# Two transformer blocks: latent and windowed attention, gated linear attention, MLPs

A Trainium2 kernel in Tile, and a series of changes to it. Each change is traced through the code, then its result is given.

The kernel runs two blocks on 256 tokens of width 2048, held transposed as 16 chunks of 128 features in `hT`. Most projections stream their weights in K tiles of four chunks through `w_parts`, where ScalarE and VectorE split them into `hi` and `lo`, and TensorE sums the products of high and low parts in PSUM banks from `psb` (5 slots) and `pss` (3 slots). The channel gain of a norm before a projection of `hT` is either put into `hT` or folded into the weight rows by `fold`, and its row factor is in most cases applied later. Attention heads and other small work are Python generators held by `Side`, which are stepped between weight parts. Tiles take slots of tagged pools at their first write, and waits generated from the recorded reads and writes order engines and DMAs.

## The inputs

The reference program's inputs, by name, type and shape:

~~~text
x: float32 [1, 256, 2048]
positions: int32 [1, 256]
norm_attn_pre: float32 [1, 2048]
norm_attn_post: float32 [1, 2048]
w_in: float32 [1, 2048, 4160]
q_latent_norm: float32 [1, 512]
kv_latent_norm: float32 [1, 512]
w_uq: float32 [1, 512, 1536]
w_ukv: float32 [1, 512, 2048]
w_out: float32 [1, 2048, 2048]
norm_mlp_pre: float32 [1, 2048]
norm_mlp_post: float32 [1, 2048]
w_up: float32 [1, 2048, 8192]
w_down: float32 [1, 8192, 2048]
norm1_g_2: float32 [1, 2048]
w_in_2: float32 [1, 2048, 4640]
attn_q_norm_g_2: float32 [1, 128]
attn_k_norm_g_2: float32 [1, 128]
attn_sink_2: float32 [1, 8]
gla_wa2_fwd_2: float32 [1, 16, 512]
gla_ba_fwd_2: float32 [1, 512]
gla_wa2_bwd_2: float32 [1, 16, 512]
gla_ba_bwd_2: float32 [1, 512]
gla_out_norm_g_2: float32 [1, 256]
w_out_2: float32 [1, 2048, 2048]
norm2_g_2: float32 [1, 2048]
w_up_2: float32 [1, 2048, 11264]
conv_w_2: float32 [1, 3, 11264]
conv_b_2: float32 [1, 11264]
w_down_2: float32 [1, 5632, 2048]
~~~

## The kernel

This version passes the check below. Parts that the changes do not touch are left out, as marked.

~~~python
import math
from contextlib import ExitStack
import numpy as np
import concourse.bass as bass
import concourse.tile as tile
from concourse import mybir
from concourse._compat import with_exitstack
F32 = mybir.dt.float32
F32R = mybir.dt.float32r
BF16 = mybir.dt.bfloat16
I32 = mybir.dt.int32
AF = mybir.ActivationFunctionType
ALU = mybir.AluOpType
AX = mybir.AxisListType
PSUM = bass.MemoryType.PSUM
P = 128
T = 256
D = 2048
NC = 16
EPS = 1e-6
NEG = -1e30
G_PRE1, G_CQ, G_CKV, G_PRE2, G_PRE3, G_PRE4, G_BAF, G_BAB, G_CW, G_CB = (
    0, 16, 20, 24, 40, 56, 72, 76, 80, 80 + 264)
G_N = 80 + 352
A_DM, A_DC, A_CM, A_PERM, A_IROW, A_ICOL = 0, 384, 768, 1152, 1280, 1312
A_N = 1313
B_WM, B_COS, B_SIN = 0, 512, 768
B_N = 1024
def _constants():
    i = np.arange(P)[:, None]
    j = np.arange(P)[None, :]
    def causal(f):
        return np.concatenate([f(i, j), f(i + P, j), f(i + P, j + P)], axis=1)
    def count(t, s):
        d = t - s
        c = (d >= 0) & (d <= 128)
        c = c.astype(np.float32) + ((d >= 0) & (d % 4 == 0)) + ((d >= 0) & (d % 16 == 0))
        return c.astype(np.float32)
# ... lines 39 to 51 left out
    irow = np.tile(np.concatenate([inv16, inv16])[None, :], (P, 1))
# ... lines 53 to 65 left out
    cb = np.concatenate(wm + cos + sin, axis=1).astype(np.float32)
    same = (i // 64) == (j // 64)
    mf = (same & (i <= j)).astype(np.int32)
    mb = (same & (i > j)).astype(np.int32)
    cm = np.concatenate([mf, mb], axis=1).astype(np.int32)
    return np.eye(P, dtype=np.float32), ca, cb, cm
WIDTH, RATE1, RATE2 = 2, 2, 2
@with_exitstack
def tile_two_blocks(ctx: ExitStack, tc: tile.TileContext, a: dict, out: bass.AP):
    nc = tc.nc
    wraw = ctx.enter_context(tc.tile_pool(name="wraw", bufs=3))
    whl = ctx.enter_context(tc.tile_pool(name="whl", bufs=6))
    big = ctx.enter_context(tc.tile_pool(name="big", bufs=12))
    cst = ctx.enter_context(tc.tile_pool(name="cst", bufs=1))
    scr = ctx.enter_context(tc.tile_pool(name="scr", bufs=2))
    sml = ctx.enter_context(tc.tile_pool(name="sml", bufs=4))
    psb = ctx.enter_context(tc.tile_pool(name="psb", bufs=5, space=PSUM))
    drm = ctx.enter_context(tc.tile_pool(name="drm", bufs=1, space=bass.MemoryType.DRAM))
    pss = ctx.enter_context(tc.tile_pool(name="pss", bufs=3, space=PSUM))
    def slot(shape, dt, name):
        return big.tile(shape, dt, tag="s8", name=name)
    def scratch(shape, name, dt=F32):
        return scr.tile(shape, dt, tag="t2", name=name, bufs=10)
    def junk():
        return scr.tile([P, 512], BF16, tag="junk", name="junk", bufs=2)
    def col(n, name):
        return sml.tile([P, n], F32, tag="col", name=name, bufs=24)
    def bankb(name):
        return psb.tile([P, 512], F32, tag="b", name=name)
    def banks(name):
        return pss.tile([P, 512], F32, tag="s", name=name)
    def mm(ps, lhsT, rhs, start, stop):
        nc.tensor.matmul(ps, lhsT, rhs, start=start, stop=stop, skip_group_check=True)
    def flip(ps, src, start):
        nc.tensor.matmul(ps, src, ident, start=start, stop=True, is_transpose=True, skip_group_check=True)
    def bcast_rows(src, n):
        return bass.AP(tensor=src.tensor, offset=src.offset, ap=[[0, P], [1, n]])
    ident = cst.tile([P, P], F32, tag="ident", name="ident")
    gains = cst.tile([P, G_N], F32, tag="gains", name="gains")
    mhalf = cst.tile([P, 4], F32, tag="mhalf", name="mhalf")
    hpi = cst.tile([P, 1], F32, tag="hpi", name="hpi")
    one = cst.tile([P, 1], F32, tag="one", name="one")
    nc.sync.dma_start(gains[:, :G_PRE2], a["gains"][:, :G_PRE2])
    nc.vector.memset(mhalf, -0.5)
    nc.vector.memset(one, 1.0)
    nc.vector.memset(hpi, math.pi / 2)
    nc.scalar.activation(junk()[:, :1], one, AF.Square)
    class Side:
        def __init__(self):
            self.todo, self.rate = [], 0
        def add(self, key, gen):
            self.todo.append((key, gen))
        def step(self):
            for i in range(min(WIDTH, len(self.todo))):
                try:
                    next(self.todo[i][1])
                except StopIteration:
                    del self.todo[i]
                    return
        def tick(self):
            for _ in range(self.rate):
                if self.todo:
                    self.step()
        def flush(self, keys=None):
            while any(keys is None or k in keys for k, _ in self.todo):
                self.step()
    side = Side()
    def split(hi, lo, src):
        nc.scalar.copy(hi, src)
        return nc.vector.tensor_sub(lo, src, hi.bitcast(F32))
    def rstd(ss, n, width):
        v = col(n, "v")
        nc.vector.tensor_scalar(v, ss, 1.0 / width, EPS, op0=ALU.mult, op1=ALU.add)
        r = col(n, "r")
        nc.gpsimd.tensor_tensor(r, v, mhalf[:, :n], op=ALU.pow)
        return r
    def token_sum(ps, parts, start, stop):
        n = len(parts)
        for tb in range(2):
            for i, q in enumerate(parts):
                mm(ps[:, tb:tb + 1], q[:, tb * P:(tb + 1) * P], one, start and tb == 0 and i == 0,
                   stop and i == n - 1)
    def new_T(n, name):
        tiles = [slot([P, 4, 2, T], F32R, f"{name}{j}") for j in range((n + 3) // 4)]
        return tiles
    def hl(tiles, c):
        t = tiles[c // 4]
        return t[:, c % 4, 0, :], t[:, c % 4, 1, :]
    def hl2(tiles, c):
        return tiles[c // 4][:, c % 4].rearrange("p a t -> p (a t)")
    def spread(r):
        ps = banks("spr")
        for tb in range(2):
            mm(ps[:, tb * P:(tb + 1) * P], r[:, tb:tb + 1].to_broadcast([P, P]), ident, tb == 0, True)
        return ps[:, :T]
    def gain(g):
        return gains[:, g:g + 1]
    def scaled_split(hi, lo, src, g):
        nc.scalar.activation(hi, src, AF.Copy, scale=g)
        return nc.vector.scalar_tensor_tensor(lo, src, g, hi.bitcast(F32), op0=ALU.mult, op1=ALU.subtract)
    def w_parts(nk, n, loads, pieces=1, first=False, fold=None):
        raw = wraw.tile([P, nk, n], F32, tag="raw", name="raw")
        q = nk // pieces
        for i in range(pieces):
            if first:
                fetch_xT(i, 1)
            for o, m, src in loads:
                nc.sync.dma_start(raw[:, i * q:(i + 1) * q, o:o + m],
                                  src[i * q * P:(i + 1) * q * P].rearrange("(k p) n -> p k n", p=P))
        h = nk // max(2, pieces)
        for i in range(nk // h):
            if first:
                split_xT(i)
            hi = whl.tile([P, h, n], F32R, tag="hi", name="whi")
            lo = whl.tile([P, h, n], F32R, tag="lo", name="wlo")
            r = raw[:, i * h:(i + 1) * h]
            if fold is None:
                split(hi, lo, r)
            else:
                for k in range(h):
                    scaled_split(hi[:, k], lo[:, k], r[:, k], gain(fold + i * h + k))
            yield [(i * h + k, hi[:, k], lo[:, k]) for k in range(h)]
            side.tick()
    def stream(xT, ks, loads_of, ktile=4, before=None, pieces=1, both=False, fold=None):
        nk = len(ks)
        for k0 in range(0, nk, ktile):
            kk = min(ktile, nk - k0)
            if before is not None:
                before(k0)
            for part in w_parts(kk, *loads_of(ks[k0], kk),
                                pieces=pieces if k0 == 0 else 2 if pieces > 1 and k0 == ktile else 1,
                                first=pieces > 1 and k0 == 0, fold=None if fold is None else fold + k0):
                yield [(k0 + k == 0, k0 + k == nk - 1, *hl(xT, ks[k0 + k]),
                        *([hl2(xT, ks[k0 + k])] if both else []), wh, wl) for k, wh, wl in part]
    def rows_mm(ps, tb, part, n=512):
        s = slice(tb * P, (tb + 1) * P)
        o = ps[tb][:, :n]
        for first, last, xh, xl, wh, wl in part:
            mm(o, xh[:, s], wh, first, False)
            mm(o, xh[:, s], wl, False, False)
            mm(o, xl[:, s], wh, False, last)
    def proj_b(xT, ks, loads_of, evac, n=512, before=None, fold=None):
        ps = [bankb(f"pb{tb}") for tb in range(2)]
        for part in stream(xT, ks, loads_of, before=before, fold=fold):
            for e in part:
                for tb in range(2):
                    rows_mm(ps, tb, [e], n)
        for tb in range(2):
            evac(tb, ps[tb])
    TRAIL = LEAD = 8
    def proj_last(xT, ks, loads_of, evac, done0=None, mid=None, before=None):
        ps = [bankb(f"pb{tb}") for tb in range(2)]
        held, k = [], 0
        for part in stream(xT, ks, loads_of, before=before):
            if k < len(ks) - TRAIL:
                for e in part:
                    for tb in range(2):
                        rows_mm(ps, tb, [e])
            else:
                rows_mm(ps, 0, part)
                held.append(part)
            k += len(part)
        evac(0, ps[0])
        if done0:
            done0()
        for i, part in enumerate(held):
            if i == len(held) - 1 and mid:
                mid()
            rows_mm(ps, 1, part)
        evac(1, ps[1])
    def proj_first(xT, ks, loads_of, flips, evac, n=512, fold=None):
        ps = [bankb(f"pb{tb}") for tb in range(2)]
        parts = stream(xT, ks, loads_of, fold=fold)
        got = [next(parts), next(parts)]
        flips(0, 1)
        rows_mm(ps, 0, got[0], n)
        got.append(next(parts))
        flips(0, 2)
        rows_mm(ps, 0, got[1], n)
        got.append(next(parts))
        flips(0, 3)
        rows_mm(ps, 0, got[2], n)
        flips(1, 0)
        rows_mm(ps, 0, got[3], n)
        flips(1, 1)
        rows_mm(ps, 1, got[0], n)
        rows_mm(ps, 1, got[1], n)
        flips(1, 2)
        rows_mm(ps, 1, got[2], n)
        flips(1, 3)
        rows_mm(ps, 1, got[3], n)
        for part in parts:
            for e in part:
                for tb in range(2):
                    rows_mm(ps, tb, [e], n)
        for tb in range(2):
            evac(tb, ps[tb])
    def flipper(hT, src_of):
        def flips(tb, j):
            ps = banks("fl")
            src = src_of(tb, j)
            for i in range(4):
                flip(ps[:, i * P:(i + 1) * P], src[:, i * P:(i + 1) * P], i == 0)
            hi = hT[j][:, :, 0, tb * P:(tb + 1) * P]
            lo = hT[j][:, :, 1, tb * P:(tb + 1) * P]
            pv = ps.rearrange("p (c t) -> p c t", t=P)
            split(hi, lo, pv)
        return flips
    def col4(j):
        return slice(j * 512, (j + 1) * 512)
    def mean_of(ss, n, pre, extra=None):
        t = col(1, "mt")
        nc.vector.reduce_sum(t, ss[:, :n], axis=AX.X)
        if extra is None:
            nc.vector.tensor_scalar(pre, t, 1.0 / D, EPS, op0=ALU.mult, op1=ALU.add)
        else:
            nc.vector.scalar_tensor_tensor(pre, t, 1.0 / D, extra, op0=ALU.mult, op1=ALU.add)
    def last_rstd(ss, pre):
        v = col(1, "lv")
        nc.vector.scalar_tensor_tensor(v, ss, 1.0 / D, pre, op0=ALU.mult, op1=ALU.add)
        r = col(1, "lr")
        nc.gpsimd.tensor_tensor(r, v, mhalf[:, :1], op=ALU.pow)
        return r
    def sum_squares(src, res):
        ss = col(2, "ssq")
        for tb in range(2):
            s4 = col(4, "ss4")
            for j in range(4):
                nc.scalar.activation(junk(), src[tb][:, col4(j)], AF.Square, accum_out=s4[:, j:j + 1])
                yield
            nc.vector.reduce_sum(ss[:, tb:tb + 1], s4, axis=AX.X)
            yield
        res.append(rstd(ss, 2, D))
    def proj_a(xT, ks, loads_of, evac, n=512, ktile=4, before=None, pieces=1, fold=None):
        ps = [bankb(f"pa{b}") for b in range(n // 256)]
        def body(part):
            for m in range(n // P):
                o = ps[m // 2][:, (m % 2) * T:(m % 2) * T + T]
                c = slice(m * P, (m + 1) * P)
                for first, last, xh, xl, wh, wl in part:
                    mm(o, wh[:, c], xh, first and m % 2 == 0, False)
                    mm(o, wh[:, c], xl, False, False)
                    mm(o, wl[:, c], xh, False, last)
        for part in stream(xT, ks, loads_of, ktile, before, pieces, fold=fold):
            body(part)
        evac(ps)
    turn = [0]
    def proj_m(xT, ks, loads_of, evac, fold=None):
        turn[0] ^= 1
        ps = [banks(f"pm{b}") if turn[0] and b < 3 else bankb(f"pm{b}") for b in range(4)]
        for part in stream(xT, ks, loads_of, both=True, fold=fold):
            for m in range(4):
                c = slice(m * P, (m + 1) * P)
                for first, last, xh, xl, xb, wh, wl in part:
                    mm(ps[m], wh[:, c], xb, first, last)
                    mm(ps[m][:, T:], wl[:, c], xh, False, last)
        for m in range(4):
            evac(m, ps[m][:, :T], ps[m][:, T:])
    def cols_of(w, c0, n=512):
        return lambda k, kk: (n, [(0, n, w[k * P:(k + kk) * P, c0:c0 + n])])
    def evac_hl(dst, c, ps):
        hi, lo = hl(dst, c)
        nc.scalar.copy(hi, ps)
        nc.vector.tensor_sub(lo, ps, hi.bitcast(F32))
    hT = new_T(NC, "hT")
    xT = [slot([P, 8, T], F32, f"xT{j}") for j in range(2)]
    def chunk(tiles, c, n=1):
        t = tiles[c // 8]
        return t[:, c % 8] if n == 1 else t[:, c % 8:c % 8 + n]
    def fetch_xT(k, n):
        nc.sync.dma_start(chunk(xT, k, n), a["xt"][k * P:(k + n) * P, :].rearrange("(k p) t -> p k t", p=P)
                          if n > 1 else a["xt"][k * P:(k + 1) * P, :])
    def split_xT(k):
        scaled_split(*hl(hT, k), chunk(xT, k), gain(G_PRE1 + k))
    def load_xT(k0):
        if k0 == 0:
            return
        for k in range(k0, k0 + 4, 2):
            fetch_xT(k, 2)
        for k in range(k0, k0 + 4):
            split_xT(k)
    def square_stats(src, width, res):
        sq = [slot([P, 8, T], F32, f"sq{j}") for j in range(2)]
        for j in range(2):
            for i in range(4):
                h = slice(2 * i, 2 * i + 2)
                nc.scalar.activation(sq[j][:, h], src[j][:, h], AF.Square)
                yield
        for i in range(2):
            h = slice(4 * i, 4 * i + 4)
            nc.vector.tensor_add(sq[0][:, h], sq[0][:, h], sq[1][:, h])
            yield
# ... lines 358 to 367 left out
    ca = cst.tile([P, A_N], F32, tag="cc", name="ca")
    trig = cst.tile([P, 2, T + 32], F32, tag="rot", name="trig")
# ... lines 370 to 411 left out
    w_in = a["w_in"]
    def before_first(k0):
        load_xT(k0)
        if k0 == 12:
            nc.sync.dma_start(ident, a["ident"])
            nc.sync.dma_start(ca, a["ca"])
            side.add("r1", square_stats(xT, D, r1))
            side.add("tables", load_tables())
    def latent(c0, g0, name, **kw):
        dst = new_T(4, name)
        rs = []
        def evac(ps):
            sq = [scratch([P, 2, T], "lsq") for _ in range(2)]
            for c in range(4):
                src = ps[c // 2][:, (c % 2) * T:(c % 2) * T + T]
                scaled_split(*hl(dst, c), src, gain(g0 + c))
                nc.scalar.activation(sq[c // 2][:, c % 2], src, AF.Square)
            nc.vector.tensor_add(sq[0], sq[0], sq[1])
            nc.vector.tensor_add(sq[0][:, 0], sq[0][:, 0], sq[0][:, 1])
            rs.append(sq[0])
        def total():
            pst = banks("lst")
            token_sum(pst, [rs[0][:, 0]], True, True)
            ss = col(2, "lss")
            nc.vector.tensor_copy(ss, pst[:, 0:2])
            return ss
        proj_a(hT, range(NC), cols_of(w_in, c0), evac, **kw)
        return dst, total
    def latent_rstd(ss):
        t = col(2, "lt")
        nc.vector.scalar_tensor_tensor(t, r1[0], 1.0 / 512, r1[0], op0=ALU.mult, op1=ALU.mult)
        nc.vector.tensor_mul(t, t, ss)
        r = rstd(t, 2, 1.0)
        nc.vector.tensor_mul(r, r, r1[0])
        return r
# ... lines 447 to 464 left out
    raw = wraw.tile([P, NC, 64], F32, tag="raw", name="raw")
    nc.sync.dma_start(raw, w_in[:, 4096:4160].rearrange("(k p) n -> p k n", p=P))
    ps = bankb("kr")
    for i in range(2):
        hi = whl.tile([P, 8, P], F32R, tag="hi", name="whi")
        lo = whl.tile([P, 8, P], F32R, tag="lo", name="wlo")
# ... lines 471 to 489 left out
    for pr in range(4):
        raw = wraw.tile([P, 4, 2, 192], F32, tag="raw", name="raw")
# ... lines 492 to 494 left out
        for i in range(2):
            hi = whl.tile([P, 2, 384], F32R, tag="hi", name="whi")
            lo = whl.tile([P, 2, 384], F32R, tag="lo", name="wlo")
# ... lines 498 to 519 left out
    mixes = {}
    def mix_for(chunk):
        j = chunk // 4
        if j not in mixes:
            mixes[j] = new_T(4, f"mix{j}_")
        return mixes[j]
    def attend(qT, kT, extra, v_of, scale, mask, cnt, chunk):
        ps = banks("sc")
        for i, (o, q0, nk) in enumerate(((0, 0, P), (P, P, T))):
# ... lines 529 to 572 left out
    def mla(h):
        return attend(qn[:, h, :], kn[:, h, :], (qrT[h // 2], krz[h % 2]),
                      lambda tb: vb[:, tb, h * P:(h + 1) * P], rq,
                      ca[:, A_CM:A_CM + 384], None, 8 + h)
# ... lines 577 to 606 left out
    def rope_heads(tb, ps, dst):
# ... lines 608 to 612 left out
        t1 = scr.tile([P, 4, 2, 16], F32, tag="rt", name="rt1", bufs=4)
        t2 = scr.tile([P, 4, 2, 16], F32, tag="rt", name="rt2", bufs=4)
# ... lines 615 to 618 left out
    def heads_T(nat, nh, dst_of):
        for h0 in range(0, nh, 2):
            ps = banks("hT")
            for h in range(2):
                for tb in range(2):
                    flip(ps[:, h * T + tb * P:h * T + (tb + 1) * P],
                         nat[tb][:, (h0 + h) * P:(h0 + h + 1) * P], h == 0 and tb == 0)
            nc.scalar.copy(dst_of(h0), ps.rearrange("p (h t) -> p h t", t=T))
    for nm in ("q", "k"):
        qkT[nm] = slot([P, 8, T], F32, f"a_{nm}T")
    def proj_qk(nm, c0, blk):
        nat = {}
        def evac(tb, ps):
            nat[tb] = scratch([P, 512], "nat")
            rope_heads(tb, ps, nat[tb])
# ... lines 634 to 639 left out
    def dswa(h):
        return attend(qkT["q"][:, h, :], qkT["k"][:, h, :], None,
                      lambda tb: va[:, tb, h * P:(h + 1) * P], P ** -0.5,
                      ca[:, A_DM:A_DM + 384], ca[:, A_DC:A_DC + 384], h)
# ... lines 644 to 655 left out
    MK = [8, 9, 10, 11, 12, 13, 14, 15, 0, 1, 2, 3, 4, 5, 6, 7]
    mix = [None] * 4
    def need(k0):
        side.flush(MK[k0:k0 + 4])
        for j in mixes:
            mix[j] = mixes[j][0]
    def bank3(ps):
        return ps.rearrange("p (m t) -> p m t", t=T)
    class Post:
        def __init__(self, xN, yg, ss, pre):
            self.xN, self.yg, self.ss, self.pre = xN, yg, ss, pre
        def chain(self, tb):
            r = last_rstd(self.ss[tb][:, 3:4], self.pre[tb])
            for j in range(4):
                x = self.xN[tb][:, col4(j)]
                nc.vector.scalar_tensor_tensor(x, self.yg[tb][:, col4(j)], r, x, op0=ALU.mult, op1=ALU.add)
        def src(self, tb, j):
            return self.xN[tb][:, col4(j)]
    def sums():
        return [col(4, f"ss{tb}") for tb in range(2)], [col(1, f"pre{tb}") for tb in range(2)]
# ... lines 676 to 680 left out
        def evac(tb, ps):
            nc.scalar.activation(junk(), ps, AF.Square, accum_out=ss[tb][:, g:g + 1])
            nc.vector.tensor_mul(yg[tb][:, col4(g)], ps, gp[:, col4(g)])
            if g == 2:
                mean_of(ss[tb], 3, pre[tb])
# ... lines 686 to 692 left out
    SB = 16
    ss, pre = sums()
    for sb in range(64 // SB):
# ... lines 696 to 707 left out
        for g in range(SB // 4):
            def evac(m, main, cross):
                uf = scratch([P, T], "uf")
                t = scratch([P, T], "rl")
                nc.scalar.copy(t, cross)
                nc.vector.tensor_add(t, main, t)
                nc.vector.scalar_tensor_tensor(uf, t, 0.0, t, op0=ALU.max, op1=ALU.mult)
                split(*hl(u, 4 * g + m), uf)
            cols = cols_of(a["w_up"], (sb * SB + g * 4) * P)
            if sb == 0 and g == 0:
                uN = {}
                def evac_rows(tb, ps):
                    t = scratch([P, 512], "rl")
                    uN[tb] = scratch([P, 512], "un")
                    nc.scalar.activation(t, ps, AF.Relu)
                    nc.vector.scalar_tensor_tensor(uN[tb], ps, 0.0, t, op0=ALU.max, op1=ALU.mult)
                def flip_rows():
                    f = flipper(u, lambda tb, j: uN[tb])
                    for tb in range(2):
                        f(tb, 0)
                        yield
                proj_first(hT, range(NC), cols, flips, evac_rows, fold=G_PRE2)
                side.rate = 1
                side.add("r2", sum_squares(xN, r2))
                side.add("u", flip_rows())
            else:
                proj_m(hT, range(NC), cols, evac, fold=G_PRE2)
        if sb == 0:
            side.flush(["u"])
        if end:
            hT = new_T(NC, "hT")
            post = Post(xN, acc, ss, pre)
            flips = flipper(hT, post.src)
        for g in range(4):
            def evac(tb, ps):
                o = acc[tb][:, col4(g)]
                if sb == 0:
                    nc.scalar.copy(o, ps)
                    return
                nc.vector.tensor_add(o, ps, o)
                if end:
                    nc.scalar.activation(junk(), o, AF.Square, accum_out=ss[tb][:, g:g + 1])
                    nc.vector.tensor_mul(o, o, gp[:, col4(g)])
                    if g == 2:
                        mean_of(ss[tb], 3, pre[tb], e4[:, tb:tb + 1])
            cols = lambda k, kk: (512, [(0, 512, a["w_down"][(sb * SB + k) * P:(sb * SB + k + kk) * P, col4(g)])])
            if end and g == 3:
                proj_last(u, range(SB), cols, evac, lambda: post.chain(0), lambda: flips(0, 0))
                post.chain(1)
            else:
                proj_b(u, range(SB), cols, evac)
    r3 = []
    cb_t = cst.tile([P, B_N], F32, tag="cc", name="cb_t")
    nc.sync.dma_start(cb_t, a["cb"])
    cm_t = cst.tile([P, 2 * P], I32, tag="cm", name="cm_t")
    nc.sync.dma_start(cm_t, a["cm"])
    rows = cst.tile([P, 128 + 128 + 256 + 8], F32, tag="rows", name="rows")
    gq, gk, go, snk = rows[:, 0:128], rows[:, 128:256], rows[:, 256:512], rows[:, 512:520]
    for dst, nm, n in ((gq, "attn_q_norm_g_2", 128), (gk, "attn_k_norm_g_2", 128),
                       (go, "gla_out_norm_g_2", 256), (snk, "attn_sink_2", 8)):
        nc.sync.dma_start(dst, bcast_rows(a[nm], n))
    misc = slot([P, 2, 4, T], F32, "misc")
    wa2 = misc[0:32, 1].rearrange("p (d h) t -> p d (h t)", d=2)
    nc.vector.memset(misc[0:32, 1], 0.0)
    nc.sync.dma_start(wa2[0:16, 0, :], a["gla_wa2_fwd_2"])
    nc.sync.dma_start(wa2[16:32, 1, :], a["gla_wa2_bwd_2"])
    def swapped(t):
        v = t.rearrange("p (a b) -> p a b", b=64)
        return v[:, ::-1, :]
    rts = cst.tile([P, 2, 2, 2, P], F32, tag="rot", name="rts")
    rt = {}
    for i, (nm, g) in enumerate((("q", gq), ("k", gk))):
        rt[nm] = rts[:, i]
        for tb in range(2):
            nc.vector.tensor_mul(rt[nm][:, 0, tb, :], cb_t[:, B_COS + tb * P:B_COS + (tb + 1) * P], g)
            nc.vector.tensor_mul(rt[nm][:, 1, tb, :].rearrange("p (a b) -> p a b", b=64),
                                 cb_t[:, B_SIN + tb * P:B_SIN + (tb + 1) * P].rearrange("p (a b) -> p a b", b=64),
                                 swapped(g))
    w_in2 = a["w_in_2"]
    vg = slot([P, 2, 1024], F32, "vg")
    x2 = drm.tile([T, D], F32, name="x2")
    vg0 = {}
    proj_first(hT, range(NC), cols_of(w_in2, 2560), flips, vg0.__setitem__, fold=G_PRE3)
    side.rate = 1
    side.add("r3", sum_squares(xN, r3))
    for tb in range(2):
        nc.sync.dma_start(x2[tb * P:(tb + 1) * P, :], xN[tb])
    side.flush(["r3"])
    r3q = col(2, "r3q")
    nc.vector.scalar_tensor_tensor(r3q, r3[0], 1.0 / P, r3[0], op0=ALU.mult, op1=ALU.mult)
    r3row = scratch([P, T], "r3row")
    nc.scalar.copy(r3row, spread(r3[0]))
    r3 = [r3[0][:, tb:tb + 1] for tb in range(2)]
    for tb in range(2):
        nc.scalar.activation(vg[:, tb, 0:512], vg0[tb], AF.Copy, scale=r3[tb])
    def norm_rope(nm, tb, src, nh, dst):
        n = nh * P
# ... lines 805 to 830 left out
    qkg = slot([P, 2, 4, T], F32, "qkg")
    def kg_evac(ps):
        for b in range(2):
            nc.vector.tensor_mul(qkg[:, 1, 2 * b:2 * b + 2, :], bank3(ps[b]),
                                 r3row.unsqueeze(1).to_broadcast([P, 2, T]))
# ... lines 836 to 840 left out
    kan = {tb: scratch([P, 512], "kan") for tb in range(2)}
    pst = [bankb("ka0"), bankb("ka1"), bankb("kb0"), bankb("kb1")]
    psq = [bankb("qg0"), banks("qg1")]
    side.rate = 1
    for k0 in range(0, NC, 4):
        rows_ = slice(k0 * P, (k0 + 4) * P)
        for n, loads in ((272, [(0, 272, w_in2[rows_, 1024:1296])]),
                         (272, [(0, 240, w_in2[rows_, 1296:1536]), (240, 32, w_in2[rows_, 4608:4640])]),
                         (512, [(0, 512, w_in2[rows_, 1536:2048])])):
            for part in w_parts(4, n, loads, fold=G_PRE3 + k0):
                part = [(k0 + k == 0, k0 + k == NC - 1, *hl(hT, k0 + k), wh, wl) for k, wh, wl in part]
                if n == 512:
                    for m in range(4):
                        o = psq[m // 2][:, (m % 2) * T:(m % 2) * T + T]
                        c = slice(m * P, (m + 1) * P)
                        for first, last, xh, xl, wh, wl in part:
                            mm(o, wh[:, c], xh, first and m % 2 == 0, False)
                            mm(o, wh[:, c], xl, False, False)
                            mm(o, wl[:, c], xh, False, last)
                    continue
                half = 0 if len(loads) == 1 else 1
                for first, last, xh, xl, wh, wl in part:
                    for tb in range(2):
                        o = pst[2 * half + tb][:, :272]
                        s = slice(tb * P, (tb + 1) * P)
                        mm(o, xh[:, s], wh, first, False)
                        mm(o, xh[:, s], wl, False, False)
                        mm(o, xl[:, s], wh, False, last)
    for b in range(2):
        nc.scalar.copy(qkg[:, 0, 2 * b:2 * b + 2, :], bank3(psq[b]))
# ... lines 871 to 876 left out
    def k_heads():
        for tb in range(2):
            yield from norm_rope("k", tb, pst[tb][:, :256], 2, kan[tb][:, :256])
            yield
        heads_T(kan, 2, lambda h0: kaT)
        ready.append("k")
# ... lines 883 to 890 left out
    def decay():
        for h in range(4):
            ps = banks("z")
            for d in range(2):
                mm(ps[:, d * T:(d + 1) * T], wa2[:, d, h * P:(h + 1) * P], lrT, d == 0, True)
            for d, g0 in ((0, G_BAF), (1, G_BAB)):
                ba = gains[:, g0 + h:g0 + h + 1]
                nc.scalar.activation(az[:, h, d, :], ps[:, d * T:(d + 1) * T], AF.Abs, bias=ba)
                yield
                nc.vector.tensor_scalar(zz[:, h, d, :], ps[:, d * T:(d + 1) * T], ba, 0.0, op0=ALU.add, op1=ALU.min)
        azf = az.rearrange("p h d t -> p (h d t)")
        zzf = zz.rearrange("p h d t -> p (h d t)")
        yield
        pieces = [slice(i * 512, (i + 1) * 512) for i in range(4)]
        for s in pieces:
            ins = nc.scalar.activation(azf[:, s], azf[:, s], AF.Exp, scale=-1.0)
            yield
        for s in pieces:
            with tc.issue_after(ins.ins):
                nc.scalar.activation(azf[:, s], azf[:, s], AF.Ln, bias=one)
            yield
            nc.vector.tensor_sub(zzf[:, s], zzf[:, s], azf[:, s])
        ready.append("z")
    side.rate = RATE2
    side.add("z", decay())
    proj_a(hT, range(NC), cols_of(w_in2, 2048), kg_evac, fold=G_PRE3)
    sm64 = misc[:, 0]
    nc.vector.memset(sm64, 1.0)
    nc.vector.memset(sm64[:, 0, 0:T:64], 0.0)
    nc.vector.memset(sm64[:, 1, 63:T:64], 0.0)
    nc.vector.memset(sm64[:, 2, 0:T:128], 0.0)
    nc.vector.memset(sm64[:, 3, 127:T:128], 0.0)
    att = slot([P, 4, 512], F32, "att")
    IG = 1.0 / 16.0
# ... lines 925 to 994 left out
    def window(h):
        g = h // 4
        while f"q{g}" not in ready or "k" not in ready:
            yield
        ps = banks("wsc")
        for tb in range(2):
            mm(ps[:, tb * T:(tb + 1) * T], qaT[:, h, tb * P:(tb + 1) * P], kaT[:, g, :], tb == 0, True)
        s = scratch([P, 512], "ws")
        nc.vector.scalar_tensor_tensor(s, ps, P ** -0.5, cb_t[:, B_WM:B_WM + 512], op0=ALU.mult, op1=ALU.add)
        yield
        m = col(2, "wm")
        nc.vector.reduce_max(m, s.rearrange("p (b n) -> p b n", b=2), axis=AX.X)
        nm = col(2, "wnm")
        nc.vector.tensor_scalar(nm, m, snk[:, h:h + 1], -1.0, op0=ALU.max, op1=ALU.mult)
        yield
        e = scratch([P, 512], "we")
        sm = col(2, "wsm")
        es = col(2, "wes")
        nc.scalar.activation(es, nm, AF.Exp, bias=snk[:, h:h + 1])
        for tb in range(2):
            r = slice(tb * T, (tb + 1) * T)
            nc.scalar.activation(e[:, r], s[:, r], AF.Exp, bias=nm[:, tb:tb + 1], accum_out=sm[:, tb:tb + 1])
        yield
        rs = col(2, "wrs")
        nc.vector.tensor_add(sm, sm, es)
        nc.vector.reciprocal(rs, sm)
        for tb in range(2):
            r = slice(tb * T, (tb + 1) * T)
            nc.vector.tensor_scalar(e[:, r], e[:, r], rs[:, tb:tb + 1], None, op0=ALU.mult)
        yield
        pt = banks("wpt")
        for sb in range(2):
            for tb in range(2):
                flip(pt[:, sb * T + tb * P:sb * T + (tb + 1) * P],
                     e[:, tb * T + sb * P:tb * T + (sb + 1) * P], sb == 0 and tb == 0)
        yield
        pT = scratch([P, 512], "wpT")
        nc.scalar.copy(pT, pt)
        yield
        po = banks("wpo")
        for sb in range(2):
            mm(po[:, :T], vw[:, sb, g * P:(g + 1) * P], pT[:, sb * T:(sb + 1) * T], sb == 0, sb == 1)
        yield
        evac_hl(mix_for(h), h % 4, po[:, :T])
    for blk in range(2):
        def q_heads(blk, src):
            nat = {}
            for tb in range(2):
                nat[tb] = scratch([P, 512], "nat")
                yield from norm_rope("q", tb, src[tb], 4, nat[tb])
                yield
            heads_T(nat, 4, lambda h0: qaT[:, blk * 4 + h0:blk * 4 + h0 + 2, :])
            ready.append(f"q{blk}")
        src = {}
        proj_b(hT, range(NC), cols_of(w_in2, blk * 512), src.__setitem__, fold=G_PRE3)
        side.add(f"q{blk}", q_heads(blk, src))
        for h in range(4):
            side.add(4 * blk + h, window(4 * blk + h))
    sg = slot([P, 2, 1024], F32, "sg")
    for blk in range(2):
        def evac(tb, ps):
            o = sg[:, tb, blk * 512:(blk + 1) * 512]
            nc.scalar.activation(o, ps, AF.Silu, scale=r3[tb])
            o = o.rearrange("p (h e) -> p h e", e=T)
            nc.vector.tensor_mul(o, o, go.unsqueeze(1).to_broadcast([P, 2, T]))
        proj_b(hT, range(NC), cols_of(w_in2, 3584 + blk * 512), evac, fold=G_PRE3)
    def gla_out(h):
        po = banks("gpo")
        for tb in range(2):
            for sb in range(2):
                mm(po[:, tb * T:(tb + 1) * T], att[:, h, sb * T + tb * P:sb * T + (tb + 1) * P],
                   vg[:, sb, h * 256:(h + 1) * 256], tb == 0 and sb == 0, sb == 1)
        yield
        ss = col(2, "gss")
        for tb in range(2):
            nc.scalar.activation(junk()[:, :T], po[:, tb * T:(tb + 1) * T], AF.Square, accum_out=ss[:, tb:tb + 1])
        yield
        r = rstd(ss, 2, T)
        yield
        og = scratch([P, 2, T], "og")
        for tb in range(2):
            nc.vector.scalar_tensor_tensor(og[:, tb, :], po[:, tb * T:(tb + 1) * T], r[:, tb:tb + 1],
                                           sg[:, tb, h * 256:(h + 1) * 256], op0=ALU.mult, op1=ALU.mult)
        yield
        ps = banks("ogT")
        for c in range(2):
            for tb in range(2):
                flip(ps[:, c * T + tb * P:c * T + (tb + 1) * P], og[:, tb, c * P:(c + 1) * P],
                     c == 0 and tb == 0)
        yield
        mt = mix_for(8 + 2 * h)[0]
        c0 = 2 * (h % 2)
        pv = ps.rearrange("p (c t) -> p c t", t=T)
        nc.scalar.copy(mt[:, c0:c0 + 2, 0, :], pv)
        nc.vector.tensor_sub(mt[:, c0:c0 + 2, 1, :], pv, mt[:, c0:c0 + 2, 0, :].bitcast(F32))
    xN = [slot([P, D], F32, f"xm{tb}") for tb in range(2)]
    for tb in range(2):
        nc.sync.dma_start(xN[tb], x2[tb * P:(tb + 1) * P, :])
    side.flush([f"g{h}" for h in range(4)])
    for h in range(2):
        side.add(8 + h, gla_out(h))
    proj_b(hT, range(NC), cols_of(w_in2, 3072),
           lambda tb, ps: nc.scalar.activation(vg[:, tb, 512:1024], ps, AF.Copy, scale=r3[tb]), fold=G_PRE3)
    for h in range(2, 4):
        side.add(8 + h, gla_out(h))
    MK = list(range(NC))
    def need(k0):
        side.flush([k for k in MK[k0:k0 + 4] if k < 8] + [8 + (k - 8) // 2 for k in MK[k0:k0 + 4] if k >= 8])
        for j in mixes:
            mix[j] = mixes[j][0]
    ss, pre = sums()
    hT = new_T(NC, "hT")
    z = {}
    def chain4(tb):
        r = last_rstd(ss[tb][:, 3:4], pre[tb])
        for j in range(4):
            z[tb, j] = scratch([P, 512], "z")
            nc.vector.tensor_scalar(z[tb, j], xN[tb][:, col4(j)], r, None, op0=ALU.mult)
    flips = flipper(hT, lambda tb, j: z[tb, j])
    for g in range(4):
        def evac(tb, ps):
            o = xN[tb][:, col4(g)]
            nc.vector.tensor_add(o, ps, o)
            nc.scalar.activation(junk(), o, AF.Square, accum_out=ss[tb][:, g:g + 1])
            if g == 2:
                mean_of(ss[tb], 3, pre[tb])
        if g < 3:
            proj_b(mix, MK, cols_of(a["w_out_2"], g * 512), evac, before=need)
        else:
            side.rate = 0
            proj_last(mix, MK, cols_of(a["w_out_2"], g * 512), evac, lambda: chain4(0), lambda: flips(0, 0))
            chain4(1)
    DF = 5632
    def conv(ps, cc, dst):
        w = [gains[:, G_CW + i * 88 + cc:G_CW + i * 88 + cc + 1] for i in range(3)]
        b = gains[:, G_CB + cc:G_CB + cc + 1]
        nc.scalar.activation(dst, ps, AF.Identity, bias=b, scale=w[1])
        nc.vector.scalar_tensor_tensor(dst[:, 1:T], ps[:, 0:T - 1], w[0], dst[:, 1:T], op0=ALU.mult, op1=ALU.add)
        nc.vector.scalar_tensor_tensor(dst[:, 0:T - 1], ps[:, 1:T], w[2], dst[:, 0:T - 1], op0=ALU.mult, op1=ALU.add)
    c0 = 0
    for sbn in (16, 16, 12):
        u = new_T(sbn, "u2")
        last = c0 + sbn == 44
        for g in range(sbn // 2):
            gv = {}
            f0 = (c0 + 2 * g) * P
            def loads(k, kk):
                r = slice(k * P, (k + kk) * P)
                return 512, [(0, T, a["w_up_2"][r, f0:f0 + T]), (T, T, a["w_up_2"][r, DF + f0:DF + f0 + T])]
            def gate(m, main, u=u, gv=gv, g=g, c0=c0):
                val, c = m // 2, m % 2
                if c == 0:
# ... lines 1147 to 1154 left out
                nc.vector.tensor_mul(t, gv[0], t)
                hi = u[g // 2][:, 2 * (g % 2):2 * (g % 2) + 2, 0, :]
                lo = u[g // 2][:, 2 * (g % 2):2 * (g % 2) + 2, 1, :]
                split(hi, lo, t.rearrange("p (m t) -> p m t", t=T))
            def evac(m, main, cross):
                us = scratch([P, T], "us")
                nc.scalar.copy(us, cross)
                nc.vector.tensor_add(us, main, us)
                gate(m, us)
            if c0 + g == 0:
                uN = {}
                def evac_rows(tb, ps):
                    uN[tb] = scratch([P, 512], "un")
                    nc.scalar.copy(uN[tb], ps)
                def flip_rows(gate=gate):
                    for b in range(2):
                        ps = banks("fu")
                        for m in range(2):
                            for tb in range(2):
                                flip(ps[:, m * T + tb * P:m * T + (tb + 1) * P],
                                     uN[tb][:, (2 * b + m) * P:(2 * b + m + 1) * P], m == 0 and tb == 0)
                        yield
                        for m in range(2):
                            gate(2 * b + m, ps[:, m * T:(m + 1) * T])
                            yield
                proj_first(hT, range(NC), loads, flips, evac_rows, fold=G_PRE4)
                side.rate = 1
                side.add("u", flip_rows())
            else:
                proj_m(hT, range(NC), loads, evac, fold=G_PRE4)
        side.flush()
        for g in range(4):
            def evac(tb, ps):
                o = xN[tb][:, col4(g)]
                for i in range(2 if last and g == 3 else 1):
                    n = 256 if last and g == 3 else 512
                    s = slice(i * n, (i + 1) * n)
                    nc.vector.tensor_add(o[:, s], ps[:, s], o[:, s])
                    if last:
                        nc.sync.dma_start(out[tb * P:(tb + 1) * P, g * 512 + i * n:g * 512 + (i + 1) * n], o[:, s])
# ... lines 1195 to 1200 left out
_WEIGHTS = ("w_in", "w_uq", "w_ukv", "w_out", "w_up", "w_down", "w_in_2", "w_out_2", "w_up_2", "w_down_2",
            "gla_wa2_fwd_2", "gla_wa2_bwd_2")
_ROWS = ("attn_q_norm_g_2", "attn_k_norm_g_2", "gla_out_norm_g_2",
         "attn_sink_2", "norm_attn_post", "norm_mlp_post")
_COLS = ("norm_attn_pre", "q_latent_norm", "kv_latent_norm", "norm_mlp_pre", "norm1_g_2", "norm2_g_2",
         "gla_ba_fwd_2", "gla_ba_bwd_2", "conv_w_2", "conv_b_2")
def kernel(**inputs):
# ... lines 1208 to 1222 left out
    for name, v in arrays.items():
        feed[f"in_{name}"] = v
        aps[name] = nc.dram_tensor(f"in_{name}", v.shape, mybir.dt.from_np(v.dtype), kind="ExternalInput").ap()
    out = nc.dram_tensor("out_0", (T, D), F32, kind="ExternalOutput").ap()
# ... lines 1227 to 1231 left out
~~~

## The check

Each version is built for the chip and then run in the instruction-level simulator with its race detector on. The run must end, and the outputs must be finite and agree with the reference within bounds. A version can fail by a data race (a PSUM bank conflict among them), a semaphore race, a deadlock, NaN or inf, wrong values, a read of memory that it has not written, or a refusal by the build. The simulator fills memory that was never written with NaN and refuses most reads of bytes that still belong to an earlier tile. Tile gives a tile its slot at its first write; tiles of one tag take their slots in the order in which the code first writes them, while other ready work may be reordered; a deadlock over slots is found when the kernel is built.

## Change 1, to the kernel above

~~~diff
--- before.py
+++ after.py
@@ -105,7 +105,11 @@
     mhalf = cst.tile([P, 4], F32, tag="mhalf", name="mhalf")
     hpi = cst.tile([P, 1], F32, tag="hpi", name="hpi")
     one = cst.tile([P, 1], F32, tag="one", name="one")
-    nc.sync.dma_start(gains[:, :G_PRE2], a["gains"][:, :G_PRE2])
+    warm = junk()
+    nc.vector.memset(warm, 0.0)
+    ps = bankb("warm")
+    for i in range(7):
+        mm(ps, warm[:, :P], warm, True, True)
     nc.vector.memset(mhalf, -0.5)
     nc.vector.memset(one, 1.0)
     nc.vector.memset(hpi, math.pi / 2)
@@ -169,6 +173,8 @@
         for i in range(pieces):
             if first:
                 fetch_xT(i, 1)
+                if i == 0:
+                    nc.scalar.dma_start(gains[:, :G_PRE2], a["gains"][:, :G_PRE2])
             for o, m, src in loads:
                 nc.sync.dma_start(raw[:, i * q:(i + 1) * q, o:o + m],
                                   src[i * q * P:(i + 1) * q * P].rearrange("(k p) n -> p k n", p=P))
@@ -260,7 +266,7 @@
                     rows_mm(ps, tb, [e], n)
         for tb in range(2):
             evac(tb, ps[tb])
-    def flipper(hT, src_of):
+    def flipper(hT, src_of, g0=None):
         def flips(tb, j):
             ps = banks("fl")
             src = src_of(tb, j)
@@ -269,7 +275,11 @@
             hi = hT[j][:, :, 0, tb * P:(tb + 1) * P]
             lo = hT[j][:, :, 1, tb * P:(tb + 1) * P]
             pv = ps.rearrange("p (c t) -> p c t", t=P)
-            split(hi, lo, pv)
+            if g0 is None:
+                split(hi, lo, pv)
+            else:
+                for i in range(4):
+                    scaled_split(hi[:, i], lo[:, i], pv[:, i], gain(g0 + 4 * j + i))
         return flips
     def col4(j):
         return slice(j * 512, (j + 1) * 512)
@@ -296,7 +306,7 @@
             nc.vector.reduce_sum(ss[:, tb:tb + 1], s4, axis=AX.X)
             yield
         res.append(rstd(ss, 2, D))
-    def proj_a(xT, ks, loads_of, evac, n=512, ktile=4, before=None, pieces=1, fold=None):
+    def proj_a(xT, ks, loads_of, evac, n=512, ktile=4, before=None, pieces=1):
         ps = [bankb(f"pa{b}") for b in range(n // 256)]
         def body(part):
             for m in range(n // P):
@@ -306,7 +316,7 @@
                     mm(o, wh[:, c], xh, first and m % 2 == 0, False)
                     mm(o, wh[:, c], xl, False, False)
                     mm(o, wl[:, c], xh, False, last)
-        for part in stream(xT, ks, loads_of, ktile, before, pieces, fold=fold):
+        for part in stream(xT, ks, loads_of, ktile, before, pieces):
             body(part)
         evac(ps)
     turn = [0]
@@ -737,7 +747,7 @@
         if end:
             hT = new_T(NC, "hT")
             post = Post(xN, acc, ss, pre)
-            flips = flipper(hT, post.src)
+            flips = flipper(hT, post.src, G_PRE3)
         for g in range(4):
             def evac(tb, ps):
                 o = acc[tb][:, col4(g)]
@@ -787,7 +797,7 @@
     vg = slot([P, 2, 1024], F32, "vg")
     x2 = drm.tile([T, D], F32, name="x2")
     vg0 = {}
-    proj_first(hT, range(NC), cols_of(w_in2, 2560), flips, vg0.__setitem__, fold=G_PRE3)
+    proj_first(hT, range(NC), cols_of(w_in2, 2560), flips, vg0.__setitem__)
     side.rate = 1
     side.add("r3", sum_squares(xN, r3))
     for tb in range(2):
@@ -847,7 +857,7 @@
         for n, loads in ((272, [(0, 272, w_in2[rows_, 1024:1296])]),
                          (272, [(0, 240, w_in2[rows_, 1296:1536]), (240, 32, w_in2[rows_, 4608:4640])]),
                          (512, [(0, 512, w_in2[rows_, 1536:2048])])):
-            for part in w_parts(4, n, loads, fold=G_PRE3 + k0):
+            for part in w_parts(4, n, loads):
                 part = [(k0 + k == 0, k0 + k == NC - 1, *hl(hT, k0 + k), wh, wl) for k, wh, wl in part]
                 if n == 512:
                     for m in range(4):
@@ -913,7 +923,7 @@
         ready.append("z")
     side.rate = RATE2
     side.add("z", decay())
-    proj_a(hT, range(NC), cols_of(w_in2, 2048), kg_evac, fold=G_PRE3)
+    proj_a(hT, range(NC), cols_of(w_in2, 2048), kg_evac)
     sm64 = misc[:, 0]
     nc.vector.memset(sm64, 1.0)
     nc.vector.memset(sm64[:, 0, 0:T:64], 0.0)
@@ -1046,7 +1056,7 @@
             heads_T(nat, 4, lambda h0: qaT[:, blk * 4 + h0:blk * 4 + h0 + 2, :])
             ready.append(f"q{blk}")
         src = {}
-        proj_b(hT, range(NC), cols_of(w_in2, blk * 512), src.__setitem__, fold=G_PRE3)
+        proj_b(hT, range(NC), cols_of(w_in2, blk * 512), src.__setitem__)
         side.add(f"q{blk}", q_heads(blk, src))
         for h in range(4):
             side.add(4 * blk + h, window(4 * blk + h))
@@ -1057,7 +1067,7 @@
             nc.scalar.activation(o, ps, AF.Silu, scale=r3[tb])
             o = o.rearrange("p (h e) -> p h e", e=T)
             nc.vector.tensor_mul(o, o, go.unsqueeze(1).to_broadcast([P, 2, T]))
-        proj_b(hT, range(NC), cols_of(w_in2, 3584 + blk * 512), evac, fold=G_PRE3)
+        proj_b(hT, range(NC), cols_of(w_in2, 3584 + blk * 512), evac)
     def gla_out(h):
         po = banks("gpo")
         for tb in range(2):
@@ -1094,7 +1104,7 @@
     for h in range(2):
         side.add(8 + h, gla_out(h))
     proj_b(hT, range(NC), cols_of(w_in2, 3072),
-           lambda tb, ps: nc.scalar.activation(vg[:, tb, 512:1024], ps, AF.Copy, scale=r3[tb]), fold=G_PRE3)
+           lambda tb, ps: nc.scalar.activation(vg[:, tb, 512:1024], ps, AF.Copy, scale=r3[tb]))
     for h in range(2, 4):
         side.add(8 + h, gla_out(h))
     MK = list(range(NC))
~~~

The change adds seven warm-up matmuls, moves the first `gains` load into `w_parts` on the scalar queue, and applies `G_PRE3` in `flipper` while dropping `fold` from `proj_a` and the `w_in2` weight splits. Two things are to be checked: whether every product of that `hT` with `w_in2` carries `G_PRE3` exactly once, and whether `gains[:, :G_PRE2]` is loaded before `split_xT` first reads it.

`flips` in the second block calls `scaled_split(hi[:, i], lo[:, i], pv[:, i], gain(g0 + 4 * j + i))`. Index `i` of `hT[j]` is chunk 4j + i, so chunk c gets column 40 + c, the column that `fold` gave to weight chunk c. Six sites multiply this `hT` by `w_in2`: `proj_first` at 2560, the `w_parts` loop over 1024 to 2047 and 4608 to 4639, `proj_a` at 2048, and `proj_b` at `blk * 512`, at `3584 + blk * 512` and at 3072. Each of them loses its `fold`, so the gain enters once.

`load_xT` returns at `k0 == 0`, so chunks 0 to 3 arrive through the `first` branch of `w_parts`. There the scalar queue's load stands in the fetch loop at `i == 0`, and `split_xT(i)` stands in the loop after it. Each read of columns 0 to 15 therefore waits for the load. The seven matmuls read a zeroed `warm`, and their bank is released after the seventh.

Verdict: it passes the check.

Result: the version passed the check.

## Change 2, to the kernel above

~~~diff
--- before.py
+++ after.py
@@ -315,10 +315,11 @@
         ps = [banks(f"pm{b}") if turn[0] and b < 3 else bankb(f"pm{b}") for b in range(4)]
         for part in stream(xT, ks, loads_of, both=True, fold=fold):
             for m in range(4):
-                c = slice(m * P, (m + 1) * P)
                 for first, last, xh, xl, xb, wh, wl in part:
-                    mm(ps[m], wh[:, c], xb, first, last)
-                    mm(ps[m][:, T:], wl[:, c], xh, False, last)
+                    mm(ps[m], wh[:, m * P:(m + 1) * P], xb, first, last)
+            for m in range(4):
+                for first, last, xh, xl, xb, wh, wl in part:
+                    mm(ps[m][:, T:], wl[:, m * P:(m + 1) * P], xh, False, last)
         for m in range(4):
             evac(m, ps[m][:, :T], ps[m][:, T:])
     def cols_of(w, c0, n=512):
@@ -333,7 +334,7 @@
         t = tiles[c // 8]
         return t[:, c % 8] if n == 1 else t[:, c % 8:c % 8 + n]
     def fetch_xT(k, n):
-        nc.sync.dma_start(chunk(xT, k, n), a["xt"][k * P:(k + n) * P, :].rearrange("(k p) t -> p k t", p=P)
+        (nc.sync if k else nc.scalar).dma_start(chunk(xT, k, n), a["xt"][k * P:(k + n) * P, :].rearrange("(k p) t -> p k t", p=P)
                           if n > 1 else a["xt"][k * P:(k + 1) * P, :])
     def split_xT(k):
         scaled_split(*hl(hT, k), chunk(xT, k), gain(G_PRE1 + k))
~~~

The change makes `proj_m` issue the `wh` matmuls of a part for all four banks before the `wl` matmuls, and fetches chunk 0 of `xT` on the scalar queue. Two things are to be checked: whether each bank's `first` matmul still precedes every `wl` product accumulated into `ps[m][:, T:]`, and whether `split_xT(0)` waits for the chunk fetched by `nc.scalar`.

Within a part the first loop issues `mm(ps[m], wh[:, m * P:(m + 1) * P], xb, first, last)` for all four `m`, and the second loop issues the `wl` products after it. `first` holds for chunk 0 only, which lies in the first part, so each bank gets its one `start` matmul in that first loop. It writes all 512 fp32 columns, the whole 2 KiB bank. The Trainium skill (PSUM — Partial Sum Buffer) states that this clears the bits of its own bank only and that later matmuls add where a bit is set. Matmuls complete in program order, so every `wl` product adds to `ps[m][:, T:]` after the overwrite.

`w_parts` calls `fetch_xT(0, 1)`, while `load_xT` returns at `k0 == 0` and otherwise passes 4 or more. The load names `chunk(xT, 0)` as destination and `split_xT(0)` names it as source. The recorded write and read give the split a wait on the DMA's completion semaphore, whichever queue issues it.

Verdict: it passes the check.

Result: the version passed the check.

## Change 3, to the kernel above

~~~diff
--- before.py
+++ after.py
@@ -105,7 +105,11 @@
     mhalf = cst.tile([P, 4], F32, tag="mhalf", name="mhalf")
     hpi = cst.tile([P, 1], F32, tag="hpi", name="hpi")
     one = cst.tile([P, 1], F32, tag="one", name="one")
-    nc.sync.dma_start(gains[:, :G_PRE2], a["gains"][:, :G_PRE2])
+    warm = junk()
+    nc.vector.memset(warm, 0.0)
+    ps = bankb("warm")
+    for i in range(7):
+        mm(ps, warm[:, :P], warm, True, True)
     nc.vector.memset(mhalf, -0.5)
     nc.vector.memset(one, 1.0)
     nc.vector.memset(hpi, math.pi / 2)
~~~

The change replaces the opening load of `gains[:, :G_PRE2]` with a zeroed `warm` tile and seven matmuls into a bank that is not read. Two things are to be checked: whether the bank `warm` takes from `psb` is free again for later `bankb` tiles, and whether the columns of `gains` below `G_PRE2` are written before `split_xT` and `latent` read them.

`warm` is a `junk` tile zeroed on VectorE, and the seven matmuls write the bank of `bankb("warm")`, one of the 5 slots of tag `b`. With no reader, those matmuls are the bank's only accessors, and the slot goes back when the seventh completes. Later `bankb` tiles find it free, so this place holds.

`gains` is one `cst` tile of 432 columns. The deleted `nc.sync.dma_start` carried columns 0 to 23 into it: 16 for `G_PRE1`, 4 for `G_CQ` and 4 for `G_CKV`. The inserted lines name `warm` and `ps`, not `gains`.

At `k0 == 0` the `first` branch of `w_parts` calls `split_xT(0)`, and `scaled_split` begins with `nc.scalar.activation(hi, src, AF.Copy, scale=g)`, where `g` is `gains[:, 0:1]`. `load_tables` is queued by `before_first` at `k0 == 12`, three K tiles later, and does not write `gains`. The scale operand comes from bytes that were never written.

Verdict: it reads memory that it has not written, or goes out of bounds.

Result: the version read memory that it had not written, or went out of bounds.

~~~text
RuntimeError: Attempt to read data for sbuf tensor gains_82 (id: 7) accessed memory that's uninitialized
~~~

## Change 4, to the kernel above

~~~diff
--- before.py
+++ after.py
@@ -1046,7 +1046,7 @@
             heads_T(nat, 4, lambda h0: qaT[:, blk * 4 + h0:blk * 4 + h0 + 2, :])
             ready.append(f"q{blk}")
         src = {}
-        proj_b(hT, range(NC), cols_of(w_in2, blk * 512), src.__setitem__, fold=G_PRE3)
+        proj_b(hT, range(NC), cols_of(w_in2, blk * 512), src.__setitem__)
         side.add(f"q{blk}", q_heads(blk, src))
         for h in range(4):
             side.add(4 * blk + h, window(4 * blk + h))
~~~

The change drops `fold=G_PRE3` from the `proj_b` call that projects `hT` onto the two query blocks of `w_in2`. Two things are to be checked: whether the query projections in `src` still carry the `G_PRE3` gain exactly once, and whether the plain `split` in `w_parts` writes every chunk of `hi` and `lo` that `rows_mm` reads.

`flipper` ends in `split(hi, lo, pv)`, so the second block's `hT` holds the rows of `xN` without a channel gain. `G_PRE3` reaches a `w_in2` product only by `fold`, through `scaled_split(hi[:, k], lo[:, k], r[:, k], gain(fold + i * h + k))`. This call now leaves `fold` at `None`, so columns 0 to 1023, both query blocks, carry the gain zero times. The key columns 1024 to 1279 still have `fold=G_PRE3 + k0`.

A K tile has four chunks and `h = nk // max(2, pieces)` is 2. `split(hi, lo, r)` writes both chunks of each pair, so every operand of `rows_mm` is written and this place holds.

`src` passes through `q_heads` into `qaT`, and `window` multiplies it by `kaT` in all 8 heads. The missing factor differs for each of the 2048 channels under the sum, so a scale on the result cannot supply it. The scores are wrong, and 8 of the 16 chunks of `mix` carry them into `w_out_2`.

Verdict: it gives wrong values.

Result: the version gave wrong values.

~~~text
output 0 (1, 256, 2048): relative error 2.898e-02 (under 2e-2 is asked for); farthest at (0, 78, 1128): 1.5908641815185547 for 9.401299476623535
~~~

## Change 5, on top of change 1

~~~diff
--- before.py
+++ after.py
@@ -105,11 +105,7 @@
     mhalf = cst.tile([P, 4], F32, tag="mhalf", name="mhalf")
     hpi = cst.tile([P, 1], F32, tag="hpi", name="hpi")
     one = cst.tile([P, 1], F32, tag="one", name="one")
-    warm = junk()
-    nc.vector.memset(warm, 0.0)
-    ps = bankb("warm")
-    for i in range(7):
-        mm(ps, warm[:, :P], warm, True, True)
+    nc.sync.dma_start(gains[:, :G_PRE2], a["gains"][:, :G_PRE2])
     nc.vector.memset(mhalf, -0.5)
     nc.vector.memset(one, 1.0)
     nc.vector.memset(hpi, math.pi / 2)
@@ -173,8 +169,6 @@
         for i in range(pieces):
             if first:
                 fetch_xT(i, 1)
-                if i == 0:
-                    nc.scalar.dma_start(gains[:, :G_PRE2], a["gains"][:, :G_PRE2])
             for o, m, src in loads:
                 nc.sync.dma_start(raw[:, i * q:(i + 1) * q, o:o + m],
                                   src[i * q * P:(i + 1) * q * P].rearrange("(k p) n -> p k n", p=P))
~~~

The change removes the `warm` tile and its matmuls and returns the load of `gains[:, :G_PRE2]` to the start of the kernel on the sync queue. Two things are to be checked: whether `gains[:, :G_PRE2]` is loaded before every `scaled_split` that reads it, and whether the `junk` and `psb` slots rotate correctly without the `warm` tiles.

`nc.sync.dma_start(gains[:, :G_PRE2], a["gains"][:, :G_PRE2])` stands before the memset of `mhalf`, ahead of every call of `w_parts`. Columns 0 to 23 serve `split_xT` with the 16 of `G_PRE1` and the `evac` of `latent` with the 4 of `G_CQ` and the 4 of `G_CKV`. Both read later in program order, so each read waits for the load's completion. `flipper` and `fold` use `G_PRE2` = 24 and above, outside this slice.

Tag `junk` has 2 slots. Its first user is now `junk()[:, :1]`, written by one activation; the printed later ones are likewise discarded outputs of `AF.Square`, so a slot is free when its writer completes. The `warm` bank had only its seven matmuls as accessors, and no result came from its zeros. The banks of `proj_a` need nothing from it: `first and m % 2 == 0` starts each with its own clearing matmul. The body binds `ps` anew at `ps = bankb("kr")`, and no printed `evac` reads the outer `ps`.

Verdict: it passes the check.

Result: the version passed the check.

## Change 6, on top of change 5

~~~diff
--- before.py
+++ after.py
@@ -741,7 +741,7 @@
         if end:
             hT = new_T(NC, "hT")
             post = Post(xN, acc, ss, pre)
-            flips = flipper(hT, post.src, G_PRE3)
+            flips = flipper(hT, post.src)
         for g in range(4):
             def evac(tb, ps):
                 o = acc[tb][:, col4(g)]
@@ -791,7 +791,7 @@
     vg = slot([P, 2, 1024], F32, "vg")
     x2 = drm.tile([T, D], F32, name="x2")
     vg0 = {}
-    proj_first(hT, range(NC), cols_of(w_in2, 2560), flips, vg0.__setitem__)
+    proj_first(hT, range(NC), cols_of(w_in2, 2560), flips, vg0.__setitem__, fold=G_PRE3)
     side.rate = 1
     side.add("r3", sum_squares(xN, r3))
     for tb in range(2):
~~~

The change stops passing `G_PRE3` to `flipper` for the second block's `hT` and passes `fold=G_PRE3` to the `proj_first` call on `w_in2`. Two things are to be checked: whether the folded gain columns in `proj_first` line up with the chunks of `hT`, and whether each later `w_in2` projection of that `hT` carries `G_PRE3` exactly once.

`proj_first` hands `fold` = 40 to `stream`, which adds `k0`, and `w_parts` reads `gain(fold + i * h + k)` with `h` = 2. Weight chunk `k0` + 2i + k gets gain column 40 + `k0` + 2i + k, and `stream` pairs that chunk with `hl(xT, ks[k0 + k])`. The columns line up, so this place holds for 2560 to 3071.

`flipper(hT, post.src)` leaves `g0` at `None`, so `flips` takes `split(hi, lo, pv)` and `hT` holds unscaled `xN`. In the version it starts from the gain sat in `hT`, and the other sites pass no `fold`: `w_parts(4, n, loads)`, `proj_a(hT, range(NC), cols_of(w_in2, 2048), kg_evac)`, and `proj_b` at `blk * 512`, at `3584 + blk * 512` and at 3072. Of 4640 columns, 512 carry `G_PRE3` once and 4128 carry it zero times.

Queries, keys and gates become sums over 2048 channels without their channel factor. The row factor `r3` scales whole rows and cannot replace it, so the output is finite and wrong.

Verdict: it gives wrong values.

Result: the version gave wrong values.

~~~text
output 0 (1, 256, 2048): relative error 8.102e-01 (under 2e-2 is asked for); farthest at (0, 48, 139): 57.69080352783203 for -66.00627899169922
~~~

## Change 7, on top of change 5

~~~diff
--- before.py
+++ after.py
@@ -1170,7 +1170,7 @@
                 def evac_rows(tb, ps):
                     uN[tb] = scratch([P, 512], "un")
                     nc.scalar.copy(uN[tb], ps)
-                def flip_rows(gate=gate):
+                def flip_rows():
                     for b in range(2):
                         ps = banks("fu")
                         for m in range(2):
~~~

The change removes the default argument `gate=gate` from `flip_rows`, so the generator looks up `gate` in the enclosing scope each time it runs. Two things are to be checked: whether every `gate` call made by `flip_rows` reaches the function bound to the first group's `u`, `gv` and `g`, and whether all chunks of `u` are written correctly before the down projection reads them.

`gate` is a local name of `tile_two_blocks`. `def gate(m, main, u=u, gv=gv, g=g, c0=c0)` rebinds it in every group, with that group's values fixed as defaults. `side.add("u", flip_rows())` queues a generator after `proj_first`, and none of its body has run by then. The loop moves to `g` = 1 and rebinds `gate` before `proj_m` makes its first tick. So all four calls `gate(2 * b + m, ps[:, m * T:(m + 1) * T])` reach a later group's function.

Group `g` writes `u[g // 2][:, 2 * (g % 2):2 * (g % 2) + 2, 0, :]` and its `lo` twin: group 0 owns indices 0 and 1 of `u[0]`, group 1 owns 2 and 3. Group 0 evacuates by `evac_rows`, so `flip_rows` is its way into `u`, and its two chunks stay unwritten.

`u[0]` sits in an 8 KiB slot of tag `s8` that earlier tiles used. The down projection reads its chunk 0 and meets bytes of such a tile; a chip would sum stale data there.

Verdict: it reads memory that it has not written, or goes out of bounds.

Result: the version read memory that it had not written, or went out of bounds.

~~~text
RuntimeError: Attempt to read data for sbuf tensor u20_12255 (id: 1802) accessed memory that's potentially conflicting with
  - att_10322 (line 86, id: 1459)
~~~

## Change 8, on top of change 5

~~~diff
--- before.py
+++ after.py
@@ -169,6 +169,8 @@
         for i in range(pieces):
             if first:
                 fetch_xT(i, 1)
+                if i == 0:
+                    nc.scalar.dma_start(gains[:, :G_PRE2], a["gains"][:, :G_PRE2])
             for o, m, src in loads:
                 nc.sync.dma_start(raw[:, i * q:(i + 1) * q, o:o + m],
                                   src[i * q * P:(i + 1) * q * P].rearrange("(k p) n -> p k n", p=P))
@@ -319,10 +321,11 @@
         ps = [banks(f"pm{b}") if turn[0] and b < 3 else bankb(f"pm{b}") for b in range(4)]
         for part in stream(xT, ks, loads_of, both=True, fold=fold):
             for m in range(4):
-                c = slice(m * P, (m + 1) * P)
                 for first, last, xh, xl, xb, wh, wl in part:
-                    mm(ps[m], wh[:, c], xb, first, last)
-                    mm(ps[m][:, T:], wl[:, c], xh, False, last)
+                    mm(ps[m], wh[:, m * P:(m + 1) * P], xb, first, last)
+            for m in range(4):
+                for first, last, xh, xl, xb, wh, wl in part:
+                    mm(ps[m][:, T:], wl[:, m * P:(m + 1) * P], xh, False, last)
         for m in range(4):
             evac(m, ps[m][:, :T], ps[m][:, T:])
     def cols_of(w, c0, n=512):
@@ -337,7 +340,7 @@
         t = tiles[c // 8]
         return t[:, c % 8] if n == 1 else t[:, c % 8:c % 8 + n]
     def fetch_xT(k, n):
-        nc.sync.dma_start(chunk(xT, k, n), a["xt"][k * P:(k + n) * P, :].rearrange("(k p) t -> p k t", p=P)
+        (nc.sync if k else nc.scalar).dma_start(chunk(xT, k, n), a["xt"][k * P:(k + n) * P, :].rearrange("(k p) t -> p k t", p=P)
                           if n > 1 else a["xt"][k * P:(k + 1) * P, :])
     def split_xT(k):
         scaled_split(*hl(hT, k), chunk(xT, k), gain(G_PRE1 + k))
~~~

The change adds a second load of `gains[:, :G_PRE2]` on the scalar queue, fetches chunk 0 of `xT` there, and splits the matmul loop of `proj_m` in two. Two things are to be checked: whether both writes of `gains` are ordered against each other and against its readers, and whether `wl` products accumulate in `ps[m][:, T:]` only after that bank's `first` matmul.

The sync load at the top and the new `nc.scalar.dma_start` in `w_parts` write the same 24 columns of `gains` from the same source. The Trainium skill (DMA: Bandwidth & Descriptors) states that only a wait on the first DMA's completion semaphore orders a second one. The two writes are recorded on one tile, so the scalar queue gets that wait before it issues its load. `split_xT(i)` stands in the loop after the fetches, so its reads wait for the second load. `fetch_xT(0, 1)` writes `chunk(xT, 0)`, which `split_xT(0)` reads, and that pair gets its own wait.

In `proj_m` the `wh` loop over four `m` ends before the `wl` loop begins. Chunk 0 lies in the first part, so each of the four banks receives its `first` matmul, over all 512 columns, in that part's `wh` loop. Matmuls complete in program order, and a start clears only its own 2 KiB bank. Each `wl` product adds to columns 256 to 511 after that.

Verdict: it passes the check.

Result: the version passed the check.

## Change 9, on top of change 1

~~~diff
--- before.py
+++ after.py
@@ -325,10 +325,11 @@
         ps = [banks(f"pm{b}") if turn[0] and b < 3 else bankb(f"pm{b}") for b in range(4)]
         for part in stream(xT, ks, loads_of, both=True, fold=fold):
             for m in range(4):
-                c = slice(m * P, (m + 1) * P)
                 for first, last, xh, xl, xb, wh, wl in part:
-                    mm(ps[m], wh[:, c], xb, first, last)
-                    mm(ps[m][:, T:], wl[:, c], xh, False, last)
+                    mm(ps[m], wh[:, m * P:(m + 1) * P], xb, first, last)
+            for m in range(4):
+                for first, last, xh, xl, xb, wh, wl in part:
+                    mm(ps[m][:, T:], wl[:, m * P:(m + 1) * P], xh, False, last)
         for m in range(4):
             evac(m, ps[m][:, :T], ps[m][:, T:])
     def cols_of(w, c0, n=512):
@@ -343,7 +344,7 @@
         t = tiles[c // 8]
         return t[:, c % 8] if n == 1 else t[:, c % 8:c % 8 + n]
     def fetch_xT(k, n):
-        nc.sync.dma_start(chunk(xT, k, n), a["xt"][k * P:(k + n) * P, :].rearrange("(k p) t -> p k t", p=P)
+        (nc.sync if k else nc.scalar).dma_start(chunk(xT, k, n), a["xt"][k * P:(k + n) * P, :].rearrange("(k p) t -> p k t", p=P)
                           if n > 1 else a["xt"][k * P:(k + 1) * P, :])
     def split_xT(k):
         scaled_split(*hl(hT, k), chunk(xT, k), gain(G_PRE1 + k))
@@ -747,7 +748,7 @@
         if end:
             hT = new_T(NC, "hT")
             post = Post(xN, acc, ss, pre)
-            flips = flipper(hT, post.src, G_PRE3)
+            flips = flipper(hT, post.src)
         for g in range(4):
             def evac(tb, ps):
                 o = acc[tb][:, col4(g)]
@@ -797,7 +798,7 @@
     vg = slot([P, 2, 1024], F32, "vg")
     x2 = drm.tile([T, D], F32, name="x2")
     vg0 = {}
-    proj_first(hT, range(NC), cols_of(w_in2, 2560), flips, vg0.__setitem__)
+    proj_first(hT, range(NC), cols_of(w_in2, 2560), flips, vg0.__setitem__, fold=G_PRE3)
     side.rate = 1
     side.add("r3", sum_squares(xN, r3))
     for tb in range(2):
~~~

The change splits the loop of `proj_m`, fetches chunk 0 of `xT` on the scalar queue, and moves `G_PRE3` from `flipper` to the `proj_first` call on `w_in2`. Two things are to be checked: whether every `w_in2` projection of that `hT` carries `G_PRE3` exactly once, and whether each bank's `first` matmul in `proj_m` precedes its `wl` products.

`flipper(hT, post.src)` leaves `g0` at `None`, so `flips` takes `split(hi, lo, pv)` and `hT` holds `xN` without a channel gain. `G_PRE3` can then enter only by `fold`, which `proj_first` passes for columns 2560 to 3071. The version it starts from kept the gain in `hT`, so the other sites split the weight plainly: `w_parts(4, n, loads)`, `proj_a` at 2048, and `proj_b` at `blk * 512`, at `3584 + blk * 512` and at 3072. Of 4640 columns, 512 carry the gain once and 4128 carry it zero times.

In `proj_m` the `wh` loop of the first part holds the `first` matmul of all four banks, and the `wl` loop follows it on TensorE, whose matmuls complete in order. That place holds. Chunk 0 of `xT` is a recorded write that `split_xT(0)` waits for.

Queries, keys and gates are therefore sums lacking a factor per channel. `r3` scales whole rows and cannot supply it, so the output is finite and wrong.

Verdict: it gives wrong values.

Result: the version gave wrong values.

~~~text
output 0 (1, 256, 2048): relative error 8.102e-01 (under 2e-2 is asked for); farthest at (0, 48, 139): 57.6907844543457 for -66.00627899169922
~~~
